# A change to a kernel

A Trainium2 kernel in raw Bass. Each change is traced through the code before it is run; then its result is given, and at the end why.

## The inputs

From the reference program:

~~~python
D_MODEL = 1024
BATCH = 1
SEQ = 512
DEPTH = 1
DEC_BATCH = 8
DEC_SEQ = 1
PAST_LEN = 2048
PAGE_SIZE = 128
N_META = 16
M_HEADS = 4
M_DK = D_MODEL // (2 * M_HEADS)
M_DV = D_MODEL // (2 * M_HEADS)
M_WIDTH = M_HEADS * M_DV
M_CHUNK = 64
A_HD = 64
A_HEADS = D_MODEL // (2 * A_HD)
A_KV_HEADS = 2
A_GROUP = A_HEADS // A_KV_HEADS
A_WIDTH = A_HEADS * A_HD
WINDOW = 128
A_BLOCK = 128
MIX_WIDTH = M_WIDTH + A_WIDTH
REL_BUCKETS = 32
REL_MAX_DIST = 128
N_EXPERTS = 32
TOP_K = 4
D_FF = D_MODEL
SWIGLU_LIMIT = 7.0
SWIGLU_ALPHA = 1.702
MOE_BLOCK = 256
DN_ALPHA = (2.0 * DEPTH) ** 0.25
DN_BETA = (8.0 * DEPTH) ** -0.25
LN_EPS = 1e-5
IN_WIDTHS = (M_HEADS * M_DK, M_HEADS * M_DK, M_WIDTH, M_WIDTH, M_HEADS, M_HEADS,
             A_WIDTH, A_KV_HEADS * A_HD, A_KV_HEADS * A_HD)
N_IN = sum(IN_WIDTHS)
F32 = jnp.float32
kernel_name = 'hymba_mlstm_swa_moe_decode_step'
~~~

The reference program's inputs, by name, type and shape:

~~~text
x_prompt: float32 [1, 512, 1024]
x_sample: float32 [8, 1, 1024]
cache_swa_k: float32 [1, 8, 128, 2, 64]
cache_swa_v: float32 [1, 8, 128, 2, 64]
state_mlstm_C: float32 [1, 8, 4, 128, 128]
state_mlstm_n: float32 [1, 8, 4, 128]
state_mlstm_m: float32 [1, 8, 4]
meta_tokens: float32 [16, 1024]
rel_bias: float32 [32, 8]
w_in: float32 [1, 1024, 2824]
b_igate: float32 [1, 4]
b_fgate: float32 [1, 4]
attn_sinks: float32 [1, 8]
g_mlstm_out: float32 [1, 512]
g_attn_out: float32 [1, 512]
w_out: float32 [1, 1024, 1024]
ln1_g: float32 [1, 1024]
ln1_b: float32 [1, 1024]
w_router: float32 [1, 1024, 32]
b_router: float32 [1, 32]
w_moe1: float32 [1, 32, 1024, 2048]
b_moe1: float32 [1, 32, 2048]
w_moe2: float32 [1, 32, 1024, 1024]
b_moe2: float32 [1, 32, 1024]
ln2_g: float32 [1, 1024]
ln2_b: float32 [1, 1024]
~~~

## The kernel

This version passes the check below. Parts that the changes do not touch are left out, as marked.

~~~python
from contextlib import ExitStack
import numpy as np
import concourse.bass as bass
from concourse import mybir
ALU = mybir.AluOpType
ACT = mybir.ActivationFunctionType
F32 = mybir.dt.float32
I32 = mybir.dt.int32
U32 = mybir.dt.uint32
AX = mybir.AxisListType.X
P = 128
D = 1024
KT = D // P
SEQ, NS, NM = 512, 8, 16
NT = SEQ // P
# ... lines 16 to 21 left out
E, TOPK = 32, 4
GROUPS = (3, 3, 2, 4, 2, 3, 2, 2)
# ... lines 24 to 31 stand in the diff
WIDE = GROUPS.index(4)
YUSE = (8, 8, 4, 1)
# ... lines 34 to 40 stand in the diff
ALPHA = 2.0 ** 0.25
EPS = 1e-5
TILES = (NT, 0, 1, 2, 3)
LIMIT, SWI = 7.0, 1.702
# ... lines 45 to 47 left out
LIST_SIZES = tuple(max(GROUPS[i::4]) for i in range(4))
# ... lines 49 to 57 left out
W2 = [[8, 9, 10, 11], [12, 13, 14, 15]]
SLOTS = 16
# ... lines 60 to 108 left out
def streamed(s):
    return sum(stream_incs(t) for t in range(s % STREAM, s + 1, STREAM))
# ... lines 111 to 113 left out
BEFORE = [sum(stream_incs(t) for t in range(s, N_STREAM, STREAM)) if s < STREAM else 0 for s in range(SLOTS)]
# ... lines 115 to 119 left out
def emptied(n, engine):
    return sum(u[3] == engine for u in PLAN[:n])
def unit_index(*key):
# ... lines 123 to 130 stand in the diff
    per = XUSE[i]
    return j * (16 * per) + 16 * (per * (a // ROUND) + use)
PRIME = 2
def scattered_before(j, a, g):
    use = sum(g < GROUPS[i] for i in range(a)) if a >= 0 else -(g < GROUPS[a])
    return j * (16 * YUSE[g]) + 16 * (PRIME + use)
class Chain:
    def __init__(self, eng, sem):
        self.eng, self.sem, self.count, self.base, self.start, self.per_round = eng, sem, {}, {}, {}, {}
    def __call__(self, ins, sem=None, wait=True):
        s = self.sem if sem is None else sem
        self.count[s.name] = self.count.get(s.name, 0) + 1
        ins.then_inc(s, 1)
        if wait:
            self.eng.wait_ge(s, self.base.get(s.name, 0) + self.count[s.name])
    def loop(self, per_round):
        self.start = {s.name: self.count.get(s.name, 0) for s, _ in per_round}
        self.per_round = {s.name: n for s, n in per_round}
    def start_round(self, rnd):
        self.count = dict(self.start)
        self.base = {k: rnd * n for k, n in self.per_round.items()}
    def end_loop(self, rounds):
        for k, n in self.per_round.items():
            self.count[k] += (rounds - 1) * n
        self.base = {}
    def end_round(self):
        assert self.count == {k: self.start[k] + n for k, n in self.per_round.items()}, (self.count, self.start)
def decoder_layer(nc, x_prompt, x_sample, cache_k, cache_v, st_C, st_n, st_m, meta, rel_bias, w_in, b_ig, b_fg,
                  sinks, g_m, g_a, w_out, ln1_g, ln1_b, w_router, b_router, w1, b1, w2, b2, ln2_g, ln2_b,
                  consts, rel_consts,
                  y_prompt, y_sample, kp_out, vp_out, Cp_out, np_out, mp_out, ks_out, vs_out, Cs_out, ns_out, ms_out):
    x1_dram = nc.dram_tensor("x1_rows", (NTOK, D), F32).ap()
    y_dram = nc.dram_tensor("expert_rows", (NTOK, D), F32).ap()
# ... lines 164 to 172 left out
    with ctx:
        def sb(name, n, dt=F32):
            return ctx.enter_context(nc.sbuf_tensor(name, [P, n], dt))
        def sem(name):
            return ctx.enter_context(nc.semaphore(name))
        ring = ctx.enter_context(nc.sbuf_tensor("ring", [P, RING, 2048], F32))
        X = ctx.enter_context(nc.sbuf_tensor("X", [P, NT + 1, D], F32))
        mix = ctx.enter_context(nc.sbuf_tensor("mix", [P, NT + 1, D], F32))
# ... lines 181 to 187 left out
        cst = ctx.enter_context(nc.sbuf_tensor("cst", [P, 4, P], F32))
        ident, strict, causal, ones = (cst[:, i, :] for i in range(4))
# ... lines 190 to 197 left out
        def chunk(s):
            return ring[:, s, :].rearrange("p (k n) -> p k n", k=KT)
        def rowpair(s):
            return slot(s).rearrange("p (k n) -> p k n", k=2)
        def slot(s):
            if s < RING:
                return ring[:, s, :]
            if s < RING + 2:
                return xT_t[:, 2048 * (s - RING):2048 * (s - RING) + 2048]
            return X[:, 2 * (s - RING - 2):2 * (s - RING - 2) + 2, :].rearrange("p t n -> p (t n)")
        xT = xT_t[:, :].rearrange("p (k n) -> p k n", k=KT)
# ... lines 209 to 217 left out
        wgp = ring[:, 10, 1584:1584 + 288].rearrange("p (k n) -> p k n", k=KT)
        wgs = ring[:, 10, 1872:1936].rearrange("p (k n) -> p k n", k=KT)
# ... lines 220 to 225 left out
        wr = xT_t[:, 4096:4352].rearrange("p (k n) -> p k n", k=KT)
        br = xT_t[:, 4352:4384]
        mixT = [qmT[:, :, :].rearrange("p h n -> p (h n)")[:, 1024 * i:1024 * (i + 1)].rearrange("p (k n) -> p k n", k=KT)
# ... lines 229 to 236 left out
        b1q, b1b = knf[:, 0:512], knf[:, 512:1024]
        mf = mix[:, :, :].rearrange("p t n -> p (t n)")
# ... lines 239 to 249 stand in the diff
        SUM = vf[:, 320:480].rearrange("p (t e) -> p t e", e=E)
        GT_ = vf[:, 480:640].rearrange("p (t e) -> p t e", e=E)
# ... lines 252 to 259 left out
        x1T = vf[:, 1472:2496].rearrange("p (k n) -> p k n", k=KT)
# ... lines 261 to 326 left out
        tabf = knf[0:1, 1024 + 2 * OVER * E:1024 + 2 * OVER * E + 2 * (AHEAD + OVER)].rearrange("p (c j) -> p c j", c=2)
        tabi = ctx.enter_context(nc.sbuf_tensor("tabi", [1, 2 * (AHEAD + OVER) + 1], I32))
        tab = tabi[:, 0:2 * (AHEAD + OVER)].rearrange("p (c j) -> p c j", c=2)
        n_extra = tabi[0:1, 2 * (AHEAD + OVER):2 * (AHEAD + OVER) + 1]
        PS = ctx.enter_context(nc.psum_tensor("PS", [P, 8, 512], F32))
        def bank(i):
            return PS[:, i, :]
# ... lines 334 to 339 left out
        unit_mm, unit_act, unit_dve, dve_chain, act_chain = (sem(n) for n in ("unit_mm", "unit_act", "unit_dve", "dve_chain", "act_chain"))
# ... lines 341 to 351 left out
        lg_mm, lg_done, iota_done, top_done = (sem(n) for n in ("lg_mm", "lg_done", "iota_done", "top_done"))
        gexp_done, sel_ready, rank_mm, order_ready, extra_ready = (sem(n) for n in ("gexp_done", "sel_ready", "rank_mm", "order_ready", "extra_ready"))
# ... lines 354 to 361 stand in the diff
        gt_mm, gt_cp, b2_mm, y_ready = (sem(n) for n in ("gt_mm", "gt_cp", "b2_mm", "y_ready"))
        y_first, x1_small = (sem(n) for n in ("y_first", "x1_small"))
# ... lines 364 to 367 left out
        steps = sem("steps")
        x_in = [sem(f"x_in{i}") for i in range(NT + 1)]
        slot_in = [sem(f"slot_in{i}") for i in range(SLOTS)]
# ... lines 371 to 374 left out
        def landed_w2(j, a, c):
            return j * 8 * ROUND + (BEFORE[W2[a % 2][c]] + 16 * (a // 2 + 1))
        @block.sync
        def _(sp):
# ... lines 379 to 382 left out
            sp.dma_start(chunk(0), w_in_v[:, :, kv_col:kv_col + CH]).then_inc(slot_in[0], 16)
# ... lines 384 to 388 left out
            for s, (kind, col) in enumerate(CHUNKS):
# ... lines 390 to 393 left out
                if kind != "a":
                    sp.dma_start(chunk(s % STREAM), w_in_v[:, :, col:col + CH]).then_inc(slot_in[s % STREAM], 16)
                else:
                    first = 2 * (s - 7)
                    for m in range(2):
                        for kv in range(2):
                            a = col + HD * (first + m + G * kv)
                            sp.dma_start(chunk(s % STREAM)[:, :, P * m + HD * kv:P * m + HD * kv + HD],
                                         w_in_v[:, :, a:a + HD]).then_inc(slot_in[s % STREAM], 16)
            sp.wait_ge(unit_mm, chunk_units(BAND_LOAD - STREAM))
            sp.wait_ge(relw_out, 16)
            sp.dma_start(band, band_dram.rearrange("h r c -> r h c")).then_inc(slot_in[BAND_LOAD % STREAM], 16)
# ... lines 406 to 410 left out
            for b in range(NS):
                if b >= 2:
                    sp.wait_ge(s_num, b - 1)
                sp.dma_start(KQ[b % 2].rearrange("p w n -> p (w n)"),
                             bass.AP(row_dram.tensor, 1024 * b, [[0, P], [1, 1024]])).then_inc(kq_in[b % 2], 16)
            sp.wait_ge(s_num, NS)
            for i in range(4):
                s = W_OUT + i
                sp.wait_ge(unit_mm, chunk_units(s - STREAM))
# ... lines 420 to 431 stand in the diff
            load_chunk(0, 0, W1[0])
            sp.wait_ge(at_out, 2 * NT)
# ... lines 434 to 438 left out
            for c in (1, 6, 7, 8, 9, 10, 11):
                load_chunk(0, c, (W1 + W2[0])[c])
# ... lines 441 to 443 left out
            for c in range(2):
                load_chunk(1, 8 + c, W2[1][c])
# ... lines 446 to 448 left out
            def load_list(e, a, m, first=None):
                n = GROUPS[a]
                src = table[bass.ds(e, 1), :, 0:n, :] if first is None else table[bass.ds(e, 1), :, bass.ds(first, n), :]
                sp.dma_start(raw[a].rearrange("p g w -> p (g w)"),
                             src.rearrange("e i g w -> e i (g w)").to_broadcast([4, 32, 4 * n])).then_inc(list_in[m % 2], 16)
            def expert_at(count):
                if isinstance(count, int) and count < FIXED:
                    return count
                return sp.value_load(tab[0:1, 0, bass.ds(count, 1)], min_val=0, max_val=E - 1)
            def first_used(j, a, k):
                b = a % ROUND
                if k == 7:
                    sp.wait_ge(l1_mm, first_group(j, a + 1))
                elif k >= EARLY[b]:
                    sp.wait_ge(chunk_used, j * (10 * ROUND) + (10 * a + k + 1))
                else:
                    sp.wait_ge(chunk_used, j * (10 * ROUND) + (10 * a - 2 + k))
                sp.sem_inc(steps, 1)
            def second_used(j, a, c):
                if c == 3:
                    sp.wait_ge(l2_mm, first_group(j, a + 1))
                else:
                    sp.wait_ge(chunk_used, j * (10 * ROUND) + (10 * a + 8 + EARLY[(a + 1) % ROUND] + c))
                sp.sem_inc(steps, 1)
            def expert_loads(j, a):
                n = j * ROUND + a
                left = E - 1 - n if isinstance(n, int) else ROUND
                if left >= 1:
                    e1 = expert_at(n + 1)
                    for k in range(EARLY[a], 8):
                        first_used(j, a, k)
                        load_chunk(e1, k, W1[k])
                        if k == EARLY[a]:
                            sp.wait_ge(b1_shuf, n + 1)
                            sp.sem_inc(steps, 1)
                            load_bias(e1)
                            if left >= 3:
                                sp.wait_ge(y_done, first_group(j, a) + 2)
                                sp.sem_inc(steps, 1)
# ... lines 488 to 498 left out
            for k in range(8):
                if k < KT - 1:
                    sp.wait_ge(chunk_used, k + 1)
                else:
                    sp.wait_ge(l1_mm, first_group(0, 1))
# ... lines 504 to 507 left out
            sp.wait_ge(b1_shuf, 1)
# ... lines 509 to 511 left out
            sp.wait_ge(idx_ready, 3)
            load_list(expert_at(3), 3, 3)
            for c in range(4):
                if c < 3:
                    sp.wait_ge(chunk_used, 8 + c)
                else:
                    sp.wait_ge(l2_mm, first_group(0, 1))
                load_chunk(third, 8 + c, W2[0][c])
            sp.wait_ge(chunk_used, 11)
# ... lines 521 to 529 left out
            n_over = sp.value_load(n_extra, min_val=0, max_val=OVER)
            with sp.Fori(0, OVER) as q:
                with sp.If(q < n_over):
                    sp.wait_ge(y_done, q * 4 + (PER * ROUNDS + 2))
                    sp.sem_inc(steps, 1)
                    sp.wait_ge(idx_ready, q + AHEAD)
                    sp.sem_inc(steps, 1)
                    e = expert_at(q + AHEAD)
                    load_list(e, WIDE, 0, sp.value_load(tab[0:1, 1, bass.ds(q + AHEAD, 1)], min_val=0, max_val=LISTG - 4))
                    sp.wait_ge(b1_shuf, q + E)
                    sp.sem_inc(steps, 1)
                    load_bias(e)
                    sp.wait_ge(l2_mm, q * 4 + PER * ROUNDS)
                    sp.sem_inc(steps, 1)
                    for c in range(12):
                        load_chunk(e, c, (W1 + W2[0])[c])
            sp.wait_ge(l2_mm, n_over * 4 + PER * ROUNDS)
            sp.sem_inc(steps, 1)
# ... lines 548 to 551 left out
            for b in range(4):
                sp.wait_ge(y_out[b], n_over * 16 + 16 * (ROUNDS * YUSE[b] + PRIME))
                sp.sem_inc(steps, 1)
            for b in XBUF[WIDE]:
                sp.wait_ge(xg_in[b], n_over * 16 + 16 * ROUNDS * XUSE[b])
                sp.sem_inc(steps, 1)
            for b in range(XBUF[WIDE][0]):
                sp.wait_ge(xg_in[b], 16 * ROUNDS * XUSE[b])
# ... lines 560 to 573 left out
        def _(pool):
# ... lines 575 to 583 left out
            with nc.allow_non_contiguous_dma(reason="a few small columns"):
# ... lines 585 to 589 left out
                dma(sinkb, bass.AP(sinks.tensor, 0, [[0, P], [1, HA]])).then_inc(gb_in, 16)
                for kv in range(2):
                    for b in range(NS):
                        r0 = 32 * kv + G * b
                        dma(sks[r0:r0 + G, 0:1], bass.AP(sinks.tensor, G * kv, [[1, G], [1, 1]])).then_inc(gb_in, 16)
# ... lines 595 to 604 left out
            dma(band_dram, bass.AP(relx.tensor, relx.offset + P - 1, [list(relx.ap[0]), [-1, P], [1, 2 * P]])).then_inc(relw_out, 16)
# ... lines 606 to 626 left out
            dma(br, bass.AP(b_router.tensor, 0, [[0, P], [1, E]])).then_inc(router_in, 16)
# ... lines 628 to 655 left out
            def list_tokens(i):
                tt = TILES[i]
                r = NS if small(tt) else P
                pool.wait_ge(place_ready, i + 1)
                for k in range(TOPK):
                    nc.gpsimd.indirect_dma_start(out=table_rows, out_offset=bass.IndirectOffsetOnAxis(
# ... lines 662 to 666 left out
            dma(lng, bass.AP(ln1_g.tensor, 0, [[0, P], [1, D]])).then_inc(ln_in, 16)
            dma(lnb, bass.AP(ln1_b.tensor, 0, [[0, P], [1, D]])).then_inc(ln_in, 16)
# ... lines 669 to 671 left out
            for i in range(NT + 1):
                norm_power(i)
                if i >= 2:
# ... lines 675 to 684 stand in the diff
                    nc.gpsimd.indirect_dma_start(out=xg[i], out_offset=None, in_=x1_blocks, in_offset=bass.IndirectOffsetOnAxis(
                        ap=lists[a][:, g, 0:1].bitcast(U32), axis=0), bounds_check=4 * NTOK - 1, oob_is_err=False).then_inc(xg_in[i], 16)
            pool.wait_ge(x1_small, 48)
            pool.wait_ge(x1_out, 32)
            gather(0, None, 0)
            list_tokens(NT)
            dma(lng, bass.AP(ln2_g.tensor, 0, [[0, P], [1, D]])).then_inc(ln_in, 16)
            dma(lnb, bass.AP(ln2_b.tensor, 0, [[0, P], [1, D]])).then_inc(ln_in, 16)
            def scatter(group, a, g, earlier):
# ... lines 694 to 697 left out
                pool.sem_inc(steps, 1)
                nc.gpsimd.indirect_dma_start(out=y_dram, out_offset=bass.IndirectOffsetOnAxis(
                    ap=lists[a][0:32, g, 1:2].bitcast(U32), axis=0), in_=ysb[g], in_offset=None,
                    compute_op=ALU.add, bounds_check=NTOK - 1, oob_is_err=False).then_inc(y_out[g], 16)
            gather(1, None, 1)
            pool.wait_ge(y_first, 32)
            pool.wait_ge(y_set, 16 * (NT - 1))
# ... lines 705 to 711 stand in the diff
                for a in range(ROUND):
                    expert_rows(j, a)
            for a in range(ROUND):
                expert_rows(ROUNDS - 1, a)
# ... lines 716 to 722 stand in the diff
                pool.wait_ge(z_sum, tt)
                nc.gpsimd.tensor_scalar(zneg[:, tt:tt + 1], zsum[:, tt:tt + 1], -1.0 / D, None, ALU.mult).then_inc(z_root, 1)
            def spread_of(tt):
                o = zsq[:, tt:tt + 1]
                pool.wait_ge(z_sq, tt)
                link(nc.gpsimd.tensor_scalar(o, o, 1.0 / D, EPS, ALU.mult, ALU.add))
# ... lines 729 to 744 left out
        def _(act):
            link = Chain(act, act_chain)
            def empty(kind, a, b):
# ... lines 748 to 753 left out
                if kind == "x":
                    r = rows_of(a)
                    ins = nc.scalar.copy(xT[:, 4 * b:4 * b + 4, cols_of(a)],
# ... lines 757 to 762 left out
                elif kind == "v":
                    ins = nc.scalar.copy(vaug[:, b, :].rearrange("p (h c) -> p h c", h=H)[:, :, 0:DV],
# ... lines 765 to 778 left out
            def empty_until(first, *key):
                last = unit_index(*key)
# ... lines 781 to 826 left out
            def turned_weights(i):
# ... lines 828 to 832 left out
                if i < 2:
                    nc.scalar.copy(PTa[0:SM, kk:kk + 8:2, :], v[0:SM, 0::2, :])
                    nc.scalar.copy(PTa[:, kk + 1:kk + 8:2, :], v[:, 1::2, :]).then_inc(at_pt, 1)
                else:
                    nc.scalar.copy(PTa[:, kk:kk + 8, :], v).then_inc(at_pt, 1)
# ... lines 838 to 872 left out
            for t in range(4):
                ins = nc.scalar.copy(sproj[:, 256 * t:256 * t + 256], bank(2)[32 * t:32 * t + NS, 0:256])
            ins.then_inc(sproj_cp, 1)
            def gates_turned(n):
                first, rows = ((0, 2 * E), (2 * E, E), (3 * E, E))[n]
                act.wait_ge(gt_mm, n + 2)
                nc.scalar.copy(GTT[first:first + rows, :], bank(4)[first:first + rows, 0:P]).then_inc(gt_cp, 1)
# ... lines 880 to 884 left out
            for i in range(NT + 1):
# ... lines 886 to 889 left out
                if i == NT:
                    act.wait_ge(x1_mm, NT + 1)
                    nc.scalar.copy(x1T, PS[:, 0:2, :].rearrange("p b (k n) -> p (b k) n", n=P)).then_inc(x1_cp, 1)
# ... lines 893 to 911 stand in the diff
                for t in range(4):
                    ins = nc.scalar.mul(ysb[g][:, 256 * t:256 * t + 256], bank(BANK0[a] + g)[32 * t:32 * t + 32, 0:256],
                                        raw[a][32 * t:32 * t + 32, g, 2:3])
# ... lines 915 to 927 stand in the diff
            def first_lists(numbers):
                for n in numbers:
                    e = n if n < FIXED else act.value_load(tab[0:1, 0, n:n + 1], min_val=0, max_val=E - 1)
                    act.dma_start(raw[n].rearrange("p g w -> p (g w)"), table[bass.ds(e, 1), :, 0:GROUPS[n], :].rearrange(
# ... lines 932 to 934 left out
            store_sums(1)
# ... lines 936 to 942 stand in the diff
            store_sums(4)
            act.wait_ge(order_ready, 1)
# ... lines 945 to 958 stand in the diff
            for a in range(1, ROUND):
                expert(0, a)
            with act.Fori(1, ROUNDS - 1) as j:
                for a in range(ROUND):
                    expert(j, a)
            for a in range(ROUND):
                expert(ROUNDS - 1, a)
            n_over = act.value_load(n_extra, min_val=0, max_val=OVER)
# ... lines 967 to 978 stand in the diff
            aside = PS[:, 0:2, :].rearrange("p b n -> p (b n)")
# ... lines 980 to 996 left out
            link(nc.scalar.copy(zvar, bank(7)[:, 1:2]), z_sum)
# ... lines 998 to 1000 left out
        def _(pe):
            mm, tr = nc.tensor.matmul, nc.tensor.transpose
# ... lines 1003 to 1006 left out
            def unit(kind, a, b):
# ... lines 1008 to 1010 left out
                if old is not None:
                    emptied_unit(*PLAN[old][:3])
                if kind == "x":
# ... lines 1014 to 1016 left out
                    for k in range(4):
                        ins = tr(dst[:, P * k:P * k + r], X[0:r, a, P * (4 * b + k):P * (4 * b + k) + P], ident[0:r, 0:r])
                elif kind in ("o", "kv", "v"):
                    pair = 1 if kind == "kv" else 2
                    if b == 0:
                        for c in range(a, a + pair):
                            pe.wait_ge(slot_in[c % STREAM], streamed(c))
# ... lines 1024 to 1042 left out
                elif kind in ("k", "q", "a"):
                    c, m = a // 2, a % 2
                    if m == 0 and b == 0:
                        pe.wait_ge(slot_in[c % STREAM], streamed(c))
# ... lines 1047 to 1128 left out
            def units_until(first, *key):
                last = unit_index(*key)
# ... lines 1131 to 1217 left out
            tr(bank(5)[0:H, 0:P], CT[:, :, DV], ident).then_inc(fin_mm, 1)
# ... lines 1219 to 1229 left out
            def project(i, half, part=range(KT)):
# ... lines 1231 to 1237 left out
                if small(TILES[i]):
                    for k in range(KT):
                        if k % 2 == 0:
                            pe.wait_ge(slot_in[(s0 + k // 2) % STREAM], streamed(s0 + k // 2))
# ... lines 1242 to 1252 left out
            def turn_x1(i):
# ... lines 1254 to 1256 left out
                if 0 < i < NT:
                    pe.wait_ge(lg_done, i)
                    pe.wait_ge(place_ready, i)
# ... lines 1260 to 1272 left out
            def rank_tokens(i):
# ... lines 1274 to 1276 left out
                if i:
                    pe.wait_ge(place_ready, i)
# ... lines 1279 to 1290 left out
            def turn_small_gates():
                pe.wait_ge(gt_ready, 1)
                mm(bank(7)[0:E, 64:64 + NS], GT_[0:NS, NT, :], ident[0:NS, 0:NS], start=True, stop=True).then_inc(gt_mm, 1)
# ... lines 1294 to 1313 left out
            for i in range(1, NT + 1):
# ... lines 1315 to 1321 left out
                project(i, 1, range(KT // 2))
                turn_x1(i - 1)
                project(i, 1, range(KT // 2, KT))
# ... lines 1325 to 1347 left out
            first_list(NT)
            pe.wait_ge(y_ready, 2)
# ... lines 1350 to 1365 stand in the diff
                    first_part(a, k, s, g)
# ... lines 1367 to 1385 stand in the diff
                    if g == 0 and f % 2 == 0:
# ... lines 1387 to 1393 stand in the diff
                ins.then_inc(l2_mm, 1)
            def expert(j, a):
                n, group, nxt = j * ROUND + a, first_group(j, a), (a + 1) % ROUND
                last = isinstance(n, int) and n == E - 1
                def ahead(k):
                    if not last and k < EARLY[nxt]:
# ... lines 1400 to 1425 stand in the diff
            mm(bank(5)[0:1, 0:E], tokid[0:E, 0:1], hot, start=True, stop=True).then_inc(order_mm, 1)
            mm(bank(5)[0:1, E:2 * E], rankc, ident[0:E, 0:E], start=True, stop=True).then_inc(order_mm, 1)
            for k in range(1, 5):
                first_product(0, k, W1[k], landed_w1(0, k))
            for k in range(5, KT):
                pe.wait_ge(slot_in[W1[k]], landed_w1(0, k))
# ... lines 1432 to 1448 stand in the diff
                expert(0, a)
            with pe.Fori(1, ROUNDS - 1) as j:
                for a in range(ROUND):
                    expert(j, a)
            for a in range(ROUND):
                expert(ROUNDS - 1, a)
            n_over = pe.value_load(n_extra, min_val=0, max_val=OVER)
# ... lines 1456 to 1474 stand in the diff
            mm(bank(7)[:, 0:1], row_mean, zsum[:, NT:NT + 1], start=True, stop=True).then_inc(z_mm, 1)
            pe.wait_ge(z_sq, 1)
            mm(bank(7)[:, 1:2], row_mean, zsq[:, NT:NT + 1], start=True, stop=True).then_inc(z_mm, 1)
        @block.vector
        def _(dve):
            V = nc.vector
            link = Chain(dve, dve_chain)
# ... lines 1482 to 1571 left out
            def empty_until(first, *key):
                last = unit_index(*key)
# ... lines 1574 to 1669 left out
            dve.sem_inc(s_abc, 1)
# ... lines 1671 to 1703 left out
            dve.wait_ge(slot_in[BAND_LOAD % STREAM], streamed(BAND_LOAD))
# ... lines 1705 to 1750 left out
            dve.sem_inc(s_att, 1)
# ... lines 1752 to 1835 left out
            def give_places(i):
# ... lines 1837 to 1843 left out
                link(V.scalar_tensor_tensor(place[0:r, tt, :], idxf[0:r, tt, :], 32.0 * LISTG, r4[0:r], ALU.mult, ALU.add), place_ready)
# ... lines 1845 to 1882 left out
                                            ALU.mult, ALU.add), y_ready)
# ... lines 1884 to 1889 stand in the diff
            settle_half(0, 2, 0)
# ... lines 1891 to 1901 left out
            link(V.tensor_tensor(lists[0], bank(5)[:, 0:2 * GROUPS[0]].rearrange("p (g w) -> p g w", w=2),
                                 caddg.unsqueeze(1).to_broadcast([P, GROUPS[0], 2]), ALU.add), idx_ready)
# ... lines 1904 to 1916 left out
            settle(NT, 0)
            link(V.tensor_scalar(keyg, keyr, keyc, None, ALU.is_gt))
# ... lines 1919 to 1924 stand in the diff
            order = tab[:, 0, 0:E].rearrange("p (i h o) -> p i h o", h=4, o=2)
# ... lines 1926 to 1934 left out
            def read_list(a, m, landed, placed):
                dve.wait_ge(list_in[m % 2], landed)
                for g in range(GROUPS[a]):
                    dve.wait_ge(y_out[g], placed[g])
                dve.sem_inc(steps, 1)
                link(V.tensor_tensor(lists[a], raw[a][:, :, 0:2], cadd.unsqueeze(1).to_broadcast([P, GROUPS[a], 2]), ALU.add),
                     idx_ready)
            def count_overflow():
# ... lines 1943 to 1957 left out
                to, tb = tabf[:, 0, AHEAD:AHEAD + OVER], tabf[:, 1, AHEAD:AHEAD + OVER]
# ... lines 1959 to 1970 left out
                link(V.tensor_copy(tab[:, :, AHEAD:AHEAD + OVER], tabf[:, :, AHEAD:AHEAD + OVER]))
                link(V.tensor_copy(n_extra, cum[:, E - 1:E]), extra_ready)
            def spread_bias(n):
                dve.wait_ge(b1_in, n * 16 + 16)
                dve.sem_inc(steps, 1)
                link(V.stream_shuffle(b1b, b1q, [0] * 32), b1_shuf)
            def activations(group, a, g):
# ... lines 1978 to 1994 stand in the diff
            spread_bias(0)
# ... lines 1996 to 2007 stand in the diff
                for a in range(ROUND):
                    expert(j, a)
                link.end_round()
                dve.sem_inc(steps, 1)
# ... lines 2012 to 2024 stand in the diff
                    link.end_round()
                    dve.sem_inc(steps, 1)
# ... lines 2027 to 2054 left out
def constants():
    i = np.arange(P)
    c = np.concatenate([np.eye(P), i[:, None] < i[None, :], np.where(i[:, None] <= i[None, :], 0.0, NEG), np.ones((P, P)),
                        np.where(i[:, None] // 16 == i[None, :] // 16, 1.0 / D, 0.0)],
# ... lines 2059 to 2091 left out
~~~

## The check

Each version is built for the chip and then run in the instruction-level simulator with its race detector on. The run must end, and the outputs must be finite and agree with the reference within bounds. A version can fail by a data race, a semaphore race, a deadlock, NaN or inf, wrong values, a read of memory that it has not written, or a refusal by the build. The simulator fills memory that was never written with NaN and refuses most reads of bytes that still belong to an earlier tile.

## Change 1, to the kernel above

~~~diff
--- before.py
+++ after.py
@@ -24,8 +24,6 @@
 ROUND = len(GROUPS)
 FIRST = tuple(sum(GROUPS[:a]) for a in range(ROUND))
 PER = sum(GROUPS)
-FIRST_PAIR = tuple(sum((n + 1) // 2 for n in GROUPS[:a]) for a in range(ROUND))
-PAIRS = sum((n + 1) // 2 for n in GROUPS)
 ROUNDS = E // ROUND
 XBUF = ((0, 1, 2), (3, 4, 5), (0, 1), (2, 3, 4, 5), (0, 1), (2, 3, 4), (0, 1), (4, 5))
 XUSE = tuple(sum(i in b for b in XBUF) for i in range(6))
@@ -34,7 +32,6 @@
 AHEAD = E
 BANK0 = tuple(b[0] for b in XBUF)
 FIXED = 2
-TURN = 6
 EARLY = [1] * ROUND
 OVER = 22
 NTOK = SEQ + NS
@@ -123,8 +120,6 @@
     return [u[:3] for u in PLAN].index(key)
 def first_group(j, a):
     return j * PER + (PER * (a // ROUND) + FIRST[a % ROUND])
-def first_pair(j, a):
-    return j * PAIRS + (PAIRS * (a // ROUND) + FIRST_PAIR[a % ROUND])
 def gathered(j, a, g):
     i = XBUF[a % ROUND][g]
     use = sum(i in XBUF[b] for b in range(a % ROUND + 1))
@@ -239,11 +234,15 @@
         xg = [mf[:, 256 * i:256 * i + 256] for i in range(6)]
         xgT = [mf[:, 1536 + 256 * i:1792 + 256 * i] for i in range(6)]
         aT = [mf[:, 3072 + 256 * i:3328 + 256 * i] for i in range(2)]
+        def blocks(v):
+            return v.rearrange("p (b n) -> p b n", b=KT)
+        def every_eighth(v):
+            return v.rearrange("p (n b) -> p b n", b=KT)
         ysb = [mf[32 * i:32 * i + 32, 3584:4608] for i in range(4)]
         ht = mf[:, 4608:5120]
         qf = qmT[:, :, :].rearrange("p h n -> p (h n)")
         gt, sg = qf[:, 0:256], qf[:, 256:512]
-        lt = [qf[:, 512 + 256 * i:768 + 256 * i] for i in range(2)]
+        lt = qf[:, 512:768]
         vf = vaug[:, :, :].rearrange("p t n -> p (t n)")
         LG = vf[:, 0:160].rearrange("p (t e) -> p t e", e=E)
         SEL = vf[:, 160:320].rearrange("p (t e) -> p t e", e=E)
@@ -354,8 +353,8 @@
         place_ready, table_set, table_out, idx_ready = (sem(n) for n in ("place_ready", "table_set", "table_out", "idx_ready"))
         count_mm, order_hot, order_mm = (sem(n) for n in ("count_mm", "order_hot", "order_mm"))
         list_in = [sem("list_in0"), sem("list_in1")]
-        xt_mm, xt_ready, chunk_used, l1_mm = (sem(n) for n in ("xt_mm", "xt_ready", "chunk_used", "l1_mm"))
-        g_ready, sig_ready, a_ready, turn_mm, turn_ready = (sem(n) for n in ("g_ready", "sig_ready", "a_ready", "turn_mm", "turn_ready"))
+        xt_ready, chunk_used, l1_mm = (sem(n) for n in ("xt_ready", "chunk_used", "l1_mm"))
+        g_ready, sig_ready, turn_ready = (sem(n) for n in ("g_ready", "sig_ready", "turn_ready"))
         l2_mm, y_done, b1_shuf = (sem(n) for n in ("l2_mm", "y_done", "b1_shuf"))
         xg_in = [sem(f"xg_in{i}") for i in range(6)]
         y_out = [sem(f"y_out{i}") for i in range(4)]
@@ -420,12 +419,12 @@
                 sp.dma_start(rowpair(s % STREAM), w_out_v[:, 2 * i:2 * i + 2, :]).then_inc(slot_in[s % STREAM], 16)
             def load_chunk(e, c, s):
                 if c < 8:
-                    sp.dma_start(slot(s), w1[0, bass.ds(e, 1), P * c:P * c + P, :].rearrange(
+                    sp.dma_start(slot(s), w1[0, bass.ds(e, 1), c:D:KT, :].rearrange(
                         "e p n -> p (e n)")).then_inc(slot_in[s], 16)
                 else:
                     d = c - 8
-                    sp.dma_start(rowpair(s), w2[0, bass.ds(e, 1), 2 * P * d:2 * P * d + 2 * P, :].rearrange(
-                        "e (p k) n -> p (e k) n", k=2)).then_inc(slot_in[s], 16)
+                    sp.dma_start(rowpair(s), w2[0, bass.ds(e, 1), :, :].rearrange(
+                        "e (p k) n -> p (e k) n", k=KT)[:, 2 * d:2 * d + 2, :]).then_inc(slot_in[s], 16)
             def load_bias(e):
                 sp.dma_start(b1q[0:P:32, :], b1[0, bass.ds(e, 1), :].rearrange("e (t n) -> t (e n)", t=4)).then_inc(b1_in, 16)
             sp.wait_ge(unit_mm, chunk_units(10))
@@ -675,10 +674,10 @@
                     list_tokens(i - 2)
                 keep_rows(i)
             list_tokens(NT - 1)
-            def gather(count, xt_before, a):
+            def gather(count, turned, a):
                 pool.wait_ge(idx_ready, count + 1)
-                if xt_before is not None:
-                    pool.wait_ge(xt_mm, xt_before)
+                if turned is not None:
+                    pool.wait_ge(xt_ready, turned)
                 pool.sem_inc(steps, 1)
                 for g in range(GROUPS[a]):
                     i = XBUF[a][g]
@@ -705,7 +704,7 @@
             def expert_rows(j, a):
                 n = j * ROUND + a
                 if not (isinstance(n, int) and n + 2 >= E):
-                    gather(n + 2, first_pair(j, a + 1), (a + 2) % ROUND)
+                    gather(n + 2, first_group(j, a + 1), (a + 2) % ROUND)
                 for g in range(GROUPS[a]):
                     scatter(first_group(j, a), a, g, [scattered_before(j, a, b) for b in range(4)])
             with pool.Fori(0, ROUNDS - 1) as j:
@@ -716,7 +715,7 @@
             n_over = pool.value_load(n_extra, min_val=0, max_val=OVER)
             with pool.Fori(0, OVER) as q:
                 with pool.If(q < n_over):
-                    gather(q + AHEAD, q * 2 + PAIRS * ROUNDS, WIDE)
+                    gather(q + AHEAD, q * 4 + PER * ROUNDS, WIDE)
                     for g in range(GROUPS[WIDE]):
                         scatter(q * 4 + PER * ROUNDS, WIDE, g, [q * 16 + 16 * (ROUNDS * YUSE[b] + PRIME) for b in range(4)])
             def mean_of(tt):
@@ -893,19 +892,9 @@
                 act.wait_ge(top_done, i + 1)
                 nc.scalar.activation(gat[0:r, tt, :], top8[0:r, tt, 0:TOPK], ACT.Exp, bias=ntop[0:r, tt:tt + 1],
                                      accum_out=gsum[0:r, tt:tt + 1]).then_inc(gexp_done, 1)
-            def turned_tokens(pair, a):
-                for m in range(0, GROUPS[a], 2):
-                    act.wait_ge(xt_mm, pair + (m // 2 + 1))
-                    i, n = XBUF[a][m], 256 * min(2, GROUPS[a] - m)
-                    nc.scalar.copy(mf[:, 1536 + 256 * i:1536 + 256 * i + n], bank(6 + m // 2)[:, 0:n]).then_inc(xt_ready, 1)
             def sigmoid(group, g):
                 act.wait_ge(g_ready, group + (g + 1))
                 nc.scalar.activation(sg, gt, ACT.Sigmoid, scale=SWI).then_inc(sig_ready, 1)
-            def turned_activations(group, g):
-                act.wait_ge(turn_mm, group + (g + 1))
-                if g >= 2:
-                    act.wait_ge(l2_mm, group + (g - 1))
-                nc.scalar.copy(aT[g % 2], bank(6 + g % 2)[:, 0:256]).then_inc(turn_ready, 1)
             def weighted(group, a, g, free):
                 act.wait_ge(l2_mm, group + (g + 1))
                 act.wait_ge(y_out[g], free)
@@ -915,13 +904,10 @@
                 ins.then_inc(y_done, 1)
             def expert(j, a):
                 group = first_group(j, a)
-                if not (isinstance(j, int) and j * ROUND + a == E - 1):
-                    turned_tokens(first_pair(j, a + 1), (a + 1) % ROUND)
                 sigmoid(group, 0)
                 for g in range(GROUPS[a]):
                     if g + 1 < GROUPS[a]:
                         sigmoid(group, g + 1)
-                    turned_activations(group, g)
                     if g:
                         weighted(group, a, g - 1, scattered_before(j, a, g - 1))
                 weighted(group, a, GROUPS[a] - 1, scattered_before(j, a, GROUPS[a] - 1))
@@ -936,7 +922,6 @@
             store_sums(2)
             gates_turned(2)
             act.sem_inc(y_done, 2)
-            turned_tokens(0, 0)
             act.wait_ge(table_out, 16 * TOPK * (NT + 1))
             first_lists((0, 1))
             store_sums(3)
@@ -945,14 +930,10 @@
             first_lists((2,))
             def first_expert():
                 sigmoid(0, 0)
-                turned_activations(0, 0)
                 sigmoid(0, 1)
                 sigmoid(0, 2)
-                turned_activations(0, 1)
                 act.wait_ge(list_in[0], 32)
                 weighted(0, 0, 0, scattered_before(0, 0, 0))
-                turned_activations(0, 2)
-                turned_tokens(first_pair(0, 1), 1)
                 weighted(0, 0, 1, scattered_before(0, 0, 1))
                 weighted(0, 0, 2, scattered_before(0, 0, 2))
             first_expert()
@@ -967,12 +948,10 @@
             with act.Fori(0, OVER) as q:
                 with act.If(q < n_over):
                     group = q * 4 + PER * ROUNDS
-                    turned_tokens(q * 2 + PAIRS * ROUNDS, WIDE)
                     sigmoid(group, 0)
                     for g in range(4):
                         if g < 3:
                             sigmoid(group, g + 1)
-                        turned_activations(group, g)
                         if g:
                             weighted(group, WIDE, g - 1, q * 16 + 16 * (ROUNDS * YUSE[g - 1] + PRIME))
                     weighted(group, WIDE, 3, q * 16 + 16 * (ROUNDS * YUSE[3] + PRIME))
@@ -1350,16 +1329,6 @@
             second_biases(NT, 0, 0)
             second_biases(NT, 1, 1).then_inc(b2_mm, 1)
             turn_gates(2)
-            def turn_tokens(count, a, landed):
-                pe.wait_ge(idx_ready, count + 1)
-                for g in range(GROUPS[a]):
-                    i = XBUF[a][g]
-                    pe.wait_ge(xg_in[i], landed[g])
-                    for u in range(2):
-                        o = 256 * (g % 2) + P * u
-                        ins = tr(bank(6 + g // 2)[:, o:o + P], xg[i][:, P * u:P * u + P], ident)
-                    if g % 2 == 1 or g == GROUPS[a] - 1:
-                        ins.then_inc(xt_mm, 1)
             def first_product(a, k, s, arrived):
                 pe.wait_ge(slot_in[s], arrived)
                 for g in range(GROUPS[a]):
@@ -1367,19 +1336,12 @@
             def first_part(a, k, s, g):
                 for t in range(4):
                     ins = mm(bank(BANK0[a] + g)[32 * t:32 * t + 32, :],
-                             xgT[XBUF[a][g]][:, P * (k % 2) + 32 * (k // 2):P * (k % 2) + 32 * (k // 2) + 32],
+                             xgT[XBUF[a][g]][:, 32 * k:32 * k + 32],
                              slot(s)[:, 512 * t:512 * t + 512], start=(k == 0), stop=(k == KT - 1))
                 if k == KT - 1:
                     ins.then_inc(l1_mm, 1)
                 elif g == GROUPS[a] - 1:
                     ins.then_inc(chunk_used, 1)
-            def turn_activations(group, g):
-                pe.wait_ge(a_ready, group + (g + 1))
-                if g >= 2:
-                    pe.wait_ge(turn_ready, group + (g - 1))
-                for u in range(2):
-                    ins = tr(bank(6 + g % 2)[:, P * u:P * u + P], lt[g % 2][:, u::2], ident)
-                ins.then_inc(turn_mm, 1)
             def second_product(a, group, g, slots, arrived):
                 pe.wait_ge(turn_ready, group + (g + 1))
                 for f in range(KT):
@@ -1387,7 +1349,7 @@
                         pe.wait_ge(slot_in[slots[f // 2]], arrived[f // 2])
                     for t in range(4):
                         ins = mm(bank(BANK0[a] + g)[32 * t:32 * t + 32, 0:256],
-                                 aT[g % 2][:, P * (f % 2) + 32 * (f // 2):P * (f % 2) + 32 * (f // 2) + 32],
+                                 aT[g % 2][:, 32 * f:32 * f + 32],
                                  rowpair(slots[f // 2])[:, f % 2, 256 * t:256 * t + 256], start=(f == 0), stop=(f == KT - 1))
                     if g == GROUPS[a] - 1 and f % 2 == 1 and f < KT - 1:
                         ins.then_inc(chunk_used, 1)
@@ -1400,26 +1362,17 @@
                         first_product(nxt, k, W1[k], landed_w1(n + 1, k))
                 for k in range(EARLY[a], KT):
                     first_product(a, k, W1[k], landed_w1(n, k))
-                    if k == TURN and not last:
-                        turn_tokens(n + 1, nxt, [gathered(j, a + 1, g) for g in range(GROUPS[nxt])])
                 if not last:
-                    pe.wait_ge(xt_ready, first_pair(j, a + 2))
+                    pe.wait_ge(xt_ready, first_group(j, a + 2))
                     pe.wait_ge(y_done, group + 2)
-                ahead(0)
-                turn_activations(group, 0)
-                ahead(1)
-                turn_activations(group, 1)
+                for k in range(EARLY[nxt]):
+                    ahead(k)
                 for g in range(GROUPS[a]):
                     second_product(a, group, g, W2[a % 2], [landed_w2(j, a, c) for c in range(4)])
-                    if g + 2 < GROUPS[a]:
-                        ahead(g + 2)
-                        turn_activations(group, g + 2)
-            pe.wait_ge(place_ready, NT + 1)
-            turn_tokens(0, 0, [16] * GROUPS[0])
             pe.wait_ge(gt_cp, 4)
             second_biases(3, 3, 0)
             second_biases(3, 4, 1).then_inc(b2_mm, 1)
-            pe.wait_ge(xt_ready, 2)
+            pe.wait_ge(xt_ready, GROUPS[0])
             pe.wait_ge(y_ready, 4)
             first_product(0, 0, W1[0], landed_w1(0, 0))
             pe.wait_ge(order_hot, 1)
@@ -1432,17 +1385,10 @@
             for g in range(GROUPS[0]):
                 for k in range(5, KT):
                     first_part(0, k, W1[k], g)
-                if g == 1:
-                    turn_activations(0, 0)
-            turn_activations(0, 1)
             arrived = [landed_w2(0, 0, c) for c in range(4)]
-            second_product(0, 0, 0, W2[0], arrived)
-            turn_activations(0, 2)
-            second_product(0, 0, 1, W2[0], arrived)
-            pe.wait_ge(turn_ready, 3)
-            turn_tokens(1, 1, [gathered(0, 1, g) for g in range(GROUPS[1])])
-            second_product(0, 0, 2, W2[0], arrived)
-            pe.wait_ge(xt_ready, first_pair(0, 2))
+            for g in range(GROUPS[0]):
+                second_product(0, 0, g, W2[0], arrived)
+            pe.wait_ge(xt_ready, first_group(0, 2))
             pe.wait_ge(y_ready, NT + 1)
             first_product(1, 0, W1[0], landed_w1(1, 0))
             for a in range(1, ROUND):
@@ -1456,19 +1402,15 @@
             with pe.Fori(0, OVER) as q:
                 with pe.If(q < n_over):
                     group = q * 4 + PER * ROUNDS
-                    turn_tokens(q + AHEAD, WIDE, [q * 16 + 16 * (ROUNDS * XUSE[i] + 1) for i in XBUF[WIDE]])
-                    pe.wait_ge(xt_ready, q * 2 + (PAIRS * ROUNDS + 2))
+                    pe.wait_ge(xt_ready, q * 4 + (PER * ROUNDS + 4))
                     pe.wait_ge(y_done, group + 2)
                     extra = [q * 16 + (BEFORE[W1[k]] + 16 * (E + 1)) for k in range(KT)]
                     for k in range(KT):
                         first_product(WIDE, k, W1[k], extra[k])
-                    turn_activations(group, 0)
                     for g in range(4):
-                        if g < 3:
-                            turn_activations(group, g + 1)
                         second_product(WIDE, group, g, W2[0], [q * 16 + (BEFORE[W2[0][c]] + 16 * (E // 2 + 1)) for c in range(4)])
             pe.wait_ge(idx_ready, n_over + AHEAD)
-            pe.wait_ge(xt_ready, n_over * 2 + PAIRS * ROUNDS)
+            pe.wait_ge(xt_ready, n_over * 4 + PER * ROUNDS)
             pe.wait_ge(y_done, n_over * 4 + (PER * ROUNDS + 2))
             pe.wait_ge(z_in, 16 * (2 * NS + 1))
             pe.wait_ge(z_sum, 1)
@@ -1884,6 +1826,12 @@
             def settle_half(tt, b, half):
                 z = X[:, tt, 512 * half:512 * half + 512]
                 link(V.scalar_tensor_tensor(z, z, ALPHA, bank(b), ALU.mult, ALU.add), y_ready if half else None)
+            def turned_tokens(a, landed):
+                for g in range(GROUPS[a]):
+                    i = XBUF[a][g]
+                    dve.wait_ge(xg_in[i], landed[g])
+                    dve.sem_inc(steps, 1)
+                    link(V.transpose(blocks(xgT[i]), every_eighth(xg[i])), xt_ready)
             gate_values(NT - 1)
             dve.wait_ge(x1_small, 48)
             dve.wait_ge(b2_mm, 1)
@@ -1919,6 +1867,7 @@
             link(V.tensor_reduce(rankc, keyg, AX, ALU.add))
             link(V.tensor_scalar(hot, iota[0:E, :], rankc, None, ALU.is_equal), order_hot)
             link(V.memset(tab, 0))
+            turned_tokens(0, [16] * GROUPS[0])
             dve.wait_ge(b2_mm, 5)
             settle(3, 3)
             ids = iota[0:1, 0:E]
@@ -1978,17 +1927,21 @@
                 dve.wait_ge(l1_mm, group + (g + 1))
                 link(V.tensor_tensor(ht, bank(BANK0[a] + g), b1b, ALU.add))
                 link(V.tensor_scalar(gt, ht[:, 0::2], LIMIT, None, ALU.min), g_ready)
+                link(V.tensor_scalar(lt, ht[:, 1::2], LIMIT, -LIMIT, ALU.min, ALU.max))
+                link(V.scalar_tensor_tensor(lt, lt, 1.0, gt, ALU.add, ALU.mult))
+                dve.wait_ge(sig_ready, group + (g + 1))
+                link(V.tensor_tensor(lt, lt, sg, ALU.mult))
                 if g >= 2:
-                    dve.wait_ge(turn_mm, group + (g - 1))
-                link(V.tensor_scalar(lt[g % 2], ht[:, 1::2], LIMIT, -LIMIT, ALU.min, ALU.max))
-                link(V.scalar_tensor_tensor(lt[g % 2], lt[g % 2], 1.0, gt, ALU.add, ALU.mult))
-                dve.wait_ge(sig_ready, group + (g + 1))
-                link(V.tensor_tensor(lt[g % 2], lt[g % 2], sg, ALU.mult), a_ready)
+                    dve.wait_ge(l2_mm, group + (g - 1))
+                link(V.transpose(blocks(aT[g % 2]), every_eighth(lt)), turn_ready)
             def expert(j, a):
                 n, group, ahead = j * ROUND + a, first_group(j, a), (a + 2) % ROUND
                 if not (isinstance(n, int) and n + 2 >= E):
                     read_list(ahead, a, j * 8 * ROUND + 16 * (1 + (a + 2) // 2),
                               [scattered_before(j, a - 1, g) for g in range(GROUPS[ahead])])
+                    turned_tokens((a + 1) % ROUND, [gathered(j, a + 1, g) for g in range(GROUPS[(a + 1) % ROUND])])
+                elif n + 1 < E:
+                    turned_tokens(a + 1, [gathered(j, a + 1, g) for g in range(GROUPS[a + 1])])
                 spread_bias(n)
                 for g in range(GROUPS[a]):
                     activations(group, a, g)
@@ -1996,12 +1949,14 @@
             read_list(1, 1, 16, [16 * PRIME] * 4)
             activations(0, 0, 0)
             activations(0, 0, 1)
+            turned_tokens(1, [gathered(0, 1, g) for g in range(GROUPS[1])])
             read_list(2, 0, 32, [16 * PRIME] * 4)
             activations(0, 0, 2)
             count_overflow()
             for a in range(1, ROUND):
                 expert(0, a)
-            link.loop([(dve_chain, 3 * PER), (idx_ready, ROUND), (b1_shuf, ROUND), (g_ready, PER), (a_ready, PER)])
+            link.loop([(dve_chain, 4 * PER), (idx_ready, ROUND), (b1_shuf, ROUND), (g_ready, PER), (turn_ready, PER),
+                       (xt_ready, PER)])
             link.start = {k: v - link.per_round[k] for k, v in link.start.items()}
             with dve.Fori(1, ROUNDS - 1) as j:
                 link.start_round(j)
@@ -2012,13 +1967,14 @@
             link.end_loop(ROUNDS - 1)
             for a in range(ROUND):
                 expert(ROUNDS - 1, a)
-            link.loop([(dve_chain, 12), (idx_ready, 1), (b1_shuf, 1), (g_ready, 4), (a_ready, 4)])
+            link.loop([(dve_chain, 16), (idx_ready, 1), (b1_shuf, 1), (g_ready, 4), (turn_ready, 4), (xt_ready, 4)])
             n_over = dve.value_load(n_extra, min_val=0, max_val=OVER)
             with dve.Fori(0, OVER) as q:
                 with dve.If(q < n_over):
                     link.start_round(q)
                     read_list(WIDE, 0, q * 16 + 16 * (AHEAD // 2 + 1),
                               [q * 16 + 16 * (ROUNDS * YUSE[g] + PRIME) for g in range(4)])
+                    turned_tokens(WIDE, [q * 16 + 16 * (ROUNDS * XUSE[i] + 1) for i in XBUF[WIDE]])
                     spread_bias(q + E)
                     for g in range(4):
                         activations(q * 4 + PER * ROUNDS, WIDE, g)
~~~

### Trace

1. Hunks in diff order.
- Constants: `FIRST_PAIR`, `PAIRS`, `TURN` and `first_pair` go.
- Buffers: views `blocks` and `every_eighth` arrive; `lt` becomes one buffer, `qf[:, 512:768]`.
- Semaphores: `xt_mm`, `a_ready`, `turn_mm` go; `xt_ready` and `turn_ready` move to the Vector engine.
- SP: `load_chunk` takes other rows of `w1` and `w2`.
- Pool: `gather` waits on `xt_ready`, counted in groups.
- ACT: `turned_tokens` and `turned_activations` go.
- PE: both transpose helpers go, with their use of banks 6 and 7; operand columns become `32 * k` and `32 * f`; `place_ready` and `idx_ready` waits go.
- Vector: `turned_tokens` added, `activations` ends in a transpose into `aT`, chain totals change.

2. Does the token layout match `w1`? The skill's Vector page says its transpose gives independent 32×32 blocks, into SBUF. `xg` partition 32t+tok holds features 256t..256t+255. `every_eighth` puts column 8n+b at [b, n]; `blocks` puts [b, tok] at column 32b+tok. So `xgT[32t+n, 32b+tok]` is feature 256t+8n+b = 8p+b. `c:D:KT` loads row 8p+c on partition p, 128 rows for each c from 0 to 7. With `32 * k` both operands hold feature 8p+k. At p=37, k=5 both name 301. This closes.

3. Does the activation layout match `w2`? `lt` partition 32t+tok, column n is hidden unit 256t+n, so `aT[p, 32f+tok]` is unit 8p+f. `"e (p k) n -> p (e k) n", k=KT)[:, 2 * d:2 * d + 2, :]` gives rows 8p+2d and 8p+2d+1; `rowpair(...)[:, f % 2]` with d=f//2 is row 8p+f. The source is [128, 2, 1024], the shape of `rowpair`. This closes.

4. Are the new operands legal? Both transposes run fp32 SBUF to SBUF, 128 partitions, 256 elements as 8 runs of 32, with a 32-byte input step. Both sizes are multiples of 32 and each operand has three dimensions. The Trainium skill does not say which dtypes or how many dimensions the instruction takes; this stays a residual risk.

5. Chain totals. `PER` = 3+3+2+4+2+3+2+2 = 21. A group now links to `dve_chain` for the `ht` add, the `lt` clamp, the fused multiply and the `sg` product: 4; then `g_ready` and `turn_ready` once each. `(dve_chain, 4 * PER)` agrees, as does 16 for four groups. In a looped round, `turned_tokens((a + 1) % ROUND, ...)` covers groups 1..7 and 0, so 21 increments of `xt_ready`. `end_round` compares exactly these six keys, and no `a_ready` is left. After round 0 `xt_ready` is 3+21=24; `link.start` is 3, and at j=1 the first wait is 3+21+1=25, the right value. `end_loop` adds 2·21, giving 66. In the last round a=0..5 take the first branch, a=6 (n=30) the `elif`, a=7 neither, adding 3+2+4+2+3+2+2=18: 84 = `PER * ROUNDS`. The overflow adds 4 a trip, matching PE's `q * 4 + (PER * ROUNDS + 4)`.

6. Thresholds elsewhere. PE at n waits `first_group(j, a + 2)`, all groups through n+1: at n=1 that is 8, reached when Vector transposes expert 2 in `expert(0, 1)`. At n=30 it is 63+21=84. Pool's `gather(n + 2, first_group(j, a + 1), ...)` waits for the transposes of experts through n. Buffers of n+2 are disjoint from those of n+1 in `XBUF`, the wrap (4,5) then (0,1,2) included, so any overwritten `xg` was last read by n or earlier. This closes.

7. `xgT` overwrites. Before writing `xgT` for n+1, can PE still read that buffer for n-1? Vector waited `l1_mm` for every group of n-1 in its own `activations`, and `l1_mm` is on the last matmul of each group. The first writes, for expert 0, come after `dve.wait_ge(xg_in[i], 16)`, whose gather waits `x1_out` and `x1_small`. Bodies of the earlier readers of `mix` are left out; the printed order puts the finished x1 rows before it.

8. `aT` overwrites are the sharper question. ACT formerly waited `l2_mm` for every group in `weighted` before the next expert; Vector has `l2_mm` only for `g >= 2`. Can g=0 of n+1 overwrite `aT[0]` under the second product of n? Vector first waits `l1_mm, group + 1` of n+1. That increment is at k=7, and PE issues k=1..7 of n+1 after all second products of n. The Trainium skill's PSUM page says matmuls start and complete in program order, so `l1_mm` proves those reads finished. Inside an expert of four groups, g=2 waits `group + 1` and g=3 waits `group + 2`. This closes.

9. One `lt`, `gt` and `sg`. The transpose is linked with a wait, so `lt` is read before the next clamp. `gt` is rewritten after `sig_ready` of the former group; `sg` is rewritten by ACT after the next `g_ready`, which follows the linked product. The Vector page warns that its DRAIN does not protect same-engine reads; each step here waits through `link`.

10. PSUM. The second product writes the bank that `ht` was read from; `turn_ready` follows that read. `first_product(1, 0, ...)` uses banks 3 to 5, after `xt_ready` 6 and `y_ready`. The dropped `place_ready, NT + 1` stood before `turn_tokens(0, 0)`, and now `second_biases(3, 3, 0)` and `(3, 4, 1)` lack it. Bank 4's printed reader is covered by `gt_cp, 4`. Which bank `rank_tokens` uses is left out, so nothing is concluded from it.

11. Deadlock at the start. Vector's `turned_tokens(0)` needs gather 0, which needs `idx_ready` 1, linked earlier on Vector. It does not need `b2_mm` 5. `turned_tokens(1)` needs gather 1, hence `idx_ready` 2 from `read_list(1, ...)`, already done. For group 2 of expert 0, `l2_mm` 1 needs `turn_ready` 1, already given.

12. Deadlock in a middle trip. Vector in expert n waits for gather n+1. Pool issues that after scatter n-2, which needs `y_done` of n-2, hence PE's second product of n-2. That needs `turn_ready` of n-2 and `xt_ready` through n-1, both produced by Vector before expert n, plus `w2` slots loaded two experts earlier. `spread_bias(n)` now follows the transposes, so SP's `b1_shuf, n + 1` comes later, but gather n+1 does not need the bias of n+1. In the overflow, `read_list` gives `idx_ready`, Pool gathers after `q * 4 + PER * ROUNDS`, then Vector transposes. No cycle appears.

13. Weighing: layouts, counts and orders agree. The riskiest access is the first two `aT` writes of each expert, closed by `dve.wait_ge(l1_mm, group + (g + 1))` with PE's program order. Left over are the builder's acceptance of the three-dimensional fp32 transposes and the unseen bank behind the removed `place_ready` wait. The forecast is a pass.

Verdict before the run: it passes the check (chance of passing: 79 in 100).

### Result

The version passed the check. It also gave the right result on a Trainium2 chip.

## Why change 1 passed

A near version deadlocked:

~~~text
DeadlockException: Deadlock detected!
simulate(): machine quiescent with 12 timeline(s) still parked — deadlock:
  Core 0: DVE waits for PE, PE waits for DVE.
  The program has branches, so an instruction said to be still to come may never run.
  Core 0: DVE is stuck at I-12566 (TensorCopy, kernel.py:1870): order_mm (Sem189) is 0 and must be >= 2. PE I-6567 (Matmult, kernel.py:1379) would add 1, but comes 13 instructions after I-6553, where PE is stuck; 1 more instruction would add to it.
[cut]
~~~

From that version to this one:

~~~diff
--- before.py
+++ after.py
@@ -1827,4 +1827,10 @@
                 z = X[:, tt, 512 * half:512 * half + 512]
                 link(V.scalar_tensor_tensor(z, z, ALPHA, bank(b), ALU.mult, ALU.add), y_ready if half else None)
+            def turned_tokens(a, landed):
+                for g in range(GROUPS[a]):
+                    i = XBUF[a][g]
+                    dve.wait_ge(xg_in[i], landed[g])
+                    dve.sem_inc(steps, 1)
+                    link(V.transpose(blocks(xgT[i]), every_eighth(xg[i])), xt_ready)
             gate_values(NT - 1)
             dve.wait_ge(x1_small, 48)
@@ -1862,4 +1868,5 @@
             link(V.tensor_scalar(hot, iota[0:E, :], rankc, None, ALU.is_equal), order_hot)
             link(V.memset(tab, 0))
+            turned_tokens(0, [16] * GROUPS[0])
             dve.wait_ge(b2_mm, 5)
             settle(3, 3)
@@ -1917,10 +1924,4 @@
                 dve.sem_inc(steps, 1)
                 link(V.stream_shuffle(b1b, b1q, [0] * 32), b1_shuf)
-            def turned_tokens(a, landed):
-                for g in range(GROUPS[a]):
-                    i = XBUF[a][g]
-                    dve.wait_ge(xg_in[i], landed[g])
-                    dve.sem_inc(steps, 1)
-                    link(V.transpose(blocks(xgT[i]), every_eighth(xg[i])), xt_ready)
             def activations(group, a, g):
                 dve.wait_ge(l1_mm, group + (g + 1))
@@ -1945,5 +1946,4 @@
                 for g in range(GROUPS[a]):
                     activations(group, a, g)
-            turned_tokens(0, [16] * GROUPS[0])
             spread_bias(0)
             read_list(1, 1, 16, [16 * PRIME] * 4)
~~~

The easiest place to break is the start, where Vector and PE now feed each other. PE runs its queue in order: `pe.wait_ge(xt_ready, GROUPS[0])`, which is 3, then the first product, and only then the two matmuls that increment `order_mm`. Vector needs `order_mm` to be 2 before it can build the order table.

Three `xt_ready` increments must therefore come from Vector ahead of that wait. `turned_tokens(0, [16] * GROUPS[0])` supplies them, because it stands before `dve.wait_ge(b2_mm, 5)` and the order table. Its own input, gather 0, needs `idx_ready` 1, which the `lists[0]` add gives earlier on Vector.

In the near version the same call stood later, just before `spread_bias(0)`. The message shows Vector stuck with `order_mm` at 0 where 2 is needed, and the matmul that would add to it still behind I-6553, where PE is stuck. PE's own wait is cut from the message; it is likely the `xt_ready` wait, since the twelve matmuls of the first product (3 groups by 4) lie between it and the `order_mm` matmuls.

The deciding rule comes from the code and the message: a wait that one engine must pass before it signals another cannot depend on work queued behind that signal's consumer.

The trace in hindsight. The forecast was right. Step 11 comes nearest to deciding it: `turned_tokens(0)` "needs `idx_ready` 1, linked earlier on Vector", and "does not need `b2_mm` 5". It stops short of the other half: PE's `order_mm` matmuls stand behind `xt_ready` 3, so the transposes must precede Vector's `order_mm` wait. Steps 7 and 10 rested partly on left-out lines, and step 4 left the operand forms open. The result settles that the build accepts the transposes, that the chip gives right values with them, and that no race was reported without the removed `place_ready` wait.

To carry over. When work moves from one in-order engine to another, check that its new place in the queue comes before every wait there whose signal depends on that work, following the other engine's queue through its intervening waits.
